# A change to a kernel

A Trainium2 kernel in raw Bass. Each change is traced through the code before it is run; then its result is given, and at the end why.

## The inputs

From the reference program:

~~~python
D_MODEL = 1024
BATCH = 1
SEQ = 256
DEPTH = 2
DEC_BATCH = 8
DEC_SEQ = 1
PAST_LEN = 2048
PAGE_SIZE = 128
MIX_WIDTH = D_MODEL
HG_WIDTH = MIX_WIDTH // 2
HG_HEADS = 4
HG_DK = HG_WIDTH // HG_HEADS
HG_DV = HG_DK
POOL_WIDTH = MIX_WIDTH - HG_WIDTH
POOL_WINDOWS = (2, 4, 8, 16)
POOL_GROUPS = len(POOL_WINDOWS)
POOL_GROUP_W = POOL_WIDTH // POOL_GROUPS
POOL_BUF = max(POOL_WINDOWS) - 1
IN_WIDTH = 4 * HG_WIDTH + POOL_WIDTH
CHUNK = 64
D_FF = 2816
N_EXPERTS = 8
TOP_K = 2
D_FF_E = 1408
N_DENSE = (DEPTH + 1) // 2
N_MOE = DEPTH // 2
EPS = 1e-6
kernel_name = "hgrn2_pool_hybrid_decoder_step"
_drawn_inputs = setup_inputs
def setup_inputs(seed: int = 0) -> dict:
    key = jax.random.key(seed)
    ks = jax.random.split(key, 24)
    f32 = jnp.float32
    def nrm(k, shape, scale):
        return jax.random.normal(k, shape, f32) * scale
    return {
        "x_prompt": nrm(ks[0], (BATCH, SEQ, D_MODEL), 1.0),
        "x_sample": nrm(ks[1], (DEC_BATCH, DEC_SEQ, D_MODEL), 1.0),
        "state_hgrn": nrm(ks[2], (DEPTH, DEC_BATCH, HG_HEADS, HG_DK, HG_DV), 0.5),
        "state_pool": nrm(ks[3], (DEPTH, DEC_BATCH, POOL_BUF, POOL_WIDTH), 1.0),
        "lb_logits": nrm(ks[4], (DEPTH, HG_WIDTH), 0.5),
        "norm_mix": 1.0 + nrm(ks[5], (DEPTH, D_MODEL), 0.02),
        "w_in": nrm(ks[6], (DEPTH, D_MODEL, IN_WIDTH), D_MODEL ** -0.5),
        "w_o": nrm(ks[7], (DEPTH, MIX_WIDTH, D_MODEL), MIX_WIDTH ** -0.5),
        "hg_norm": 1.0 + nrm(ks[8], (DEPTH, HG_WIDTH), 0.02),
        "pool_w": nrm(ks[9], (DEPTH, POOL_GROUPS, POOL_GROUP_W, POOL_GROUP_W), POOL_GROUP_W ** -0.5),
        "pool_scale": 1.0 + nrm(ks[10], (DEPTH, POOL_WIDTH), 0.1),
        "norm_ffn": 1.0 + nrm(ks[11], (DEPTH, D_MODEL), 0.02),
        "ffn_w_gate": nrm(ks[12], (N_DENSE, D_MODEL, D_FF), D_MODEL ** -0.5),
        "ffn_w_up": nrm(ks[13], (N_DENSE, D_MODEL, D_FF), D_MODEL ** -0.5),
        "ffn_w_down": nrm(ks[14], (N_DENSE, D_FF, D_MODEL), D_FF ** -0.5),
        "router": nrm(ks[15], (N_MOE, D_MODEL, N_EXPERTS), D_MODEL ** -0.5),
        "moe_w_gate": nrm(ks[16], (N_MOE, N_EXPERTS, D_MODEL, D_FF_E), D_MODEL ** -0.5),
        "moe_w_up": nrm(ks[17], (N_MOE, N_EXPERTS, D_MODEL, D_FF_E), D_MODEL ** -0.5),
        "moe_w_down": nrm(ks[18], (N_MOE, N_EXPERTS, D_FF_E, D_MODEL), D_FF_E ** -0.5),
        "norm_final": 1.0 + nrm(ks[19], (D_MODEL,), 0.02),
    }
def setup_inputs(seed=0):
    import zlib
    import numpy as np
    out = dict(_drawn_inputs(seed))
    spreads = {}
    factors = {'hg_norm': 4.005, 'norm_final': 8.009, 'norm_ffn': 3.549}
    for name, (base, spread) in spreads.items():
        noise = np.random.default_rng([zlib.crc32(name.encode()), seed]).standard_normal(out[name].shape)
        drawn = base * np.exp(spread * noise) if base else spread * noise
        out[name] = __import__('jax').numpy.asarray(drawn.astype(out[name].dtype))
    for name, factor in factors.items():
        out[name] = (out[name] * factor).astype(out[name].dtype)
    return out
~~~

## The kernel

This version passes the check below. Parts that the changes do not touch are left out, as marked.

~~~python
import concourse.bass as bass
from concourse import mybir
from contextlib import ExitStack
D_MODEL = 1024
SEQ = 256
DEC = 8
DEPTH = 2
T = SEQ + DEC
KT = D_MODEL // 128
HEADS = 4
HG_WIDTH = HEADS * 128
IN_WIDTH = 5 * HG_WIDTH
POOL_BUF = 15
WINDOWS = (2, 4, 8, 16)
D_FF = 2816
FT = D_FF // 128
N_EXPERTS = 8
# ... lines 18 to 20 left out
CAP = 128
# ... lines 22 to 33 left out
V_MIX, V_FFN, V_FINAL, V_LB, V_HG, V_POOL = 0, 16, 32, 40, 48, 56
V_COLS = 64
RING = 4
PASSES = []
# ... lines 38 to 42 left out
PASS = {p[0]: p for p in PASSES}
GROUPS = (1, 0, 4, 3, 2)
IN0 = [PASS["in0"][1], PASS["in1"][1]]
WO0 = [PASS["out0"][1], PASS["out1"][1]]
GU0 = PASS["ffn_up0"][1]
# ... lines 48 to 54 left out
def build_program(nc, a, o):
# ... lines 56 to 61 left out
    ds = bass.ds
    ctx = ExitStack()
    with ctx:
        def sb(name, shape, dt=f32):
            return ctx.enter_context(nc.sbuf_tensor("sb_" + name, shape, dt))
        def sem(name):
            return ctx.enter_context(nc.semaphore(name))
# ... lines 69 to 71 left out
        before = consts[:, C_BEFORE:C_BEFORE + 128]
        iota = consts[:, C_IOTA:C_IOTA + 128]
        corr = consts[:, C_CORR:C_CORR + 4 * PAD].rearrange("p (g t) -> p g t", g=4)
        pick = consts[:, C_PICK:C_PICK + 4 * DEC].rearrange("p (g b) -> p g b", g=4)
        xT = sb("xT", [128, KT, T])
        vecs = sb("vecs", [128, V_COLS])
        lbound = sb("lbound", [128, DEPTH, HEADS])
        lspan = sb("lspan", [128, DEPTH, HEADS])
        lb_tmp = sb("lb_tmp", [128, 4, HEADS])
        eps = sb("eps", [128, 1])
        root = sb("root", [128, T])
        rstd = sb("rstd", [128, T])
        pool_w = sb("pool_w", [128, 4, 128])
        sample_kq = sb("sample_kq", [128, HEADS, DEC])
# ... lines 86 to 91 stand in the diff
        w_lo = [sb(f"w_lo{i}", [128, FE, 128], f32r) for i in range(RING)]
        router = sb("router", [128, KT, N_EXPERTS])
        logits = sb("logits", [128, 3, N_EXPERTS])
        rank = sb("rank", [128, 3, N_EXPERTS])
        first = sb("first", [128, 3, N_EXPERTS])
        second = sb("second", [128, 3, N_EXPERTS])
        chosen = sb("chosen", [128, 3, N_EXPERTS])
        picked = sb("picked", [128, 3, N_EXPERTS])
        picked_2 = sb("picked_2", [128, 3, N_EXPERTS])
        logit_rows = sb("logit_rows", [N_EXPERTS, T])
        rstd_tok = sb("rstd_tok", [128, 3])
        tops = sb("tops", [128, 4, 3])
        gates = sb("gates", [128, 3, N_EXPERTS])
        gate_parts = sb("gate_parts", [128, 3, N_EXPERTS, 2], f32r)
        slot = sb("slot", [128, 3, N_EXPERTS])
        over = sb("over", [128, 3, N_EXPERTS])
        slot_gate = sb("slot_gate", [128, N_EXPERTS])
        longest = sb("longest", [128, 1])
        longest_i = sb("longest_i", [128, 1], i32)
        arena_base = (nc.sbuf_base + 31) // 32 * 32
        arena_end = nc.sbuf_usable_end
        def at(name, shape, offset, dt=f32):
            size = 4
            for n in shape[1:]:
                size *= n
            assert arena_base + offset + size <= arena_end, (name, arena_base + offset + size - arena_end)
# ... lines 118 to 127 stand in the diff
        mix_lo = at("mix_lo", [128, KT, T], 58624, f32r)
# ... lines 129 to 142 stand in the diff
        segments = at("segments", [128, HEADS, SEQ], 109440)
        hg_tmp = at("hg_tmp", [128, HEADS, T], 80512)
        new_state = at("new_state", [128, HEADS, 128], 117632)
        pool_tail = at("pool_tail", [POOL_BUF + DEC, HG_WIDTH], 119680)
        v_rows = at("v_rows", [DEC, HG_WIDTH], 119680)
        square_w = at("square_w", [128, KT, T], 71552)
        square = at("square", [128, KT, T], 84736)
        ffn_hi = at("ffn_hi", [128, FT, T], 33280, f32r)
        ffn_lo = at("ffn_lo", [128, FT, T], 56512, f32r)
# ... lines 152 to 154 left out
        packed = at("packed", [128, N_EXPERTS, 2, KT * CAP], 0, f32r)
        slot_hot = at("slot_hot", [128, N_EXPERTS, T], 65536, f32r)
        act_e = at("act_e", [128, D_FF_E], 73984)
        hid_hi = at("hid_hi", [128, FE, CAP], 79616, f32r)
# ... lines 159 to 168 stand in the diff
        gate_w_all = at("gate_w_all", [128, KT, 128], 8448)
        up_w_all = at("up_w_all", [128, KT, 128], 12544)
        down_w_all = at("down_w_all", [128, D_MODEL], 16640)
# ... lines 172 to 178 left out
        v_saved = nc.dram_tensor("v_saved", (DEPTH, DEC * HG_WIDTH), f32).ap()
# ... lines 180 to 184 left out
        hi_done = sem("hi_done"); lo_done = sem("lo_done"); unit_used = sem("unit_used"); bank_read = sem("bank_read")
# ... lines 186 to 190 left out
        sig_done = sem("sig_done"); q_gated = sem("q_gated"); forget_done = sem("forget_done"); keys_done = sem("keys_done")
        g_gated = sem("g_gated"); logf_done = sem("logf_done"); decay_done = sem("decay_done"); segments_set = sem("segments_set")
        scores_zeroed = sem("scores_zeroed"); diff_done = sem("diff_done"); diff_exp = sem("diff_exp"); sided_done = sem("sided_done")
# ... lines 194 to 200 stand in the diff
        hgo_squared = sem("hgo_squared"); hgo_summed = sem("hgo_summed"); hgo_rooted = sem("hgo_rooted"); hgo_rstd = sem("hgo_rstd")
        hgo_scaled = sem("hgo_scaled"); mix_hi_done = sem("mix_hi_done"); mix_lo_done = sem("mix_lo_done")
        pads_zeroed = sem("pads_zeroed"); windowed = sem("windowed"); past_summed = sem("past_summed"); past_copied = sem("past_copied"); past_added = sem("past_added")
# ... lines 204 to 222 left out
        def unit_source(name, it, s):
            layer = int(name[-1])
            units = {"in": a["in_units"], "out": a["out_units"], "ffn_up": a["up_units"], "ffn_down": a["down_units"]}[name[:-1]][layer]
            return units[ds(RING * it + s, 1)].rearrange("a p k n -> p (a k) n")
        def wait_x(eng, version, kt):
            if version == 0:
                eng.wait_ge(x_in[kt // 2], 16)
            elif version in (1, 3):
                eng.wait_ge(bank_read, WO0[(version - 1) // 2] + kt + 1)
            else:
                eng.wait_ge(bank_read, DN0 + 2 * kt + 2)
# ... lines 234 to 253 left out
        def _(sp):
            for i in range(KT // 2):
                sp.dma_start(xT[:, 2 * i:2 * i + 2, :], a["x_cols"][:, 2 * i:2 * i + 2, :]).then_inc(x_in[i], 16)
            def load_state(layer):
                for i in range(4):
                    sp.dma_start(state[:, 2 * i:2 * i + 2, :, :], a["state_cols"][layer, :, 2 * i:2 * i + 2, :, :]).then_inc(state_in, 16)
            for name, n0, units, kts in PASSES:
                def load(it, s, check=True):
                    if check:
                        sp.wait_ge(lo_done, n0 + 4 * it + s - 3)
                    sp.dma_start(raw[s][:, 0:kts, :], unit_source(name, it, s)).then_inc(raw_full[s], 16)
                first = 0
                if n0 == 0:
                    load(0, 1, check=False)
                    sp.dma_start(consts[:, 0:C_BEFORE], a["consts"][:, 0:C_BEFORE]).then_inc(consts_in, 16)
                    load(0, 2, check=False)
# ... lines 270 to 276 stand in the diff
                    sp.dma_start(router[:, :, :], a["router_cols"]).then_inc(router_in, 16)
                    first = 2
                if name[:2] == "in":
# ... lines 280 to 285 stand in the diff
                            load(it, s)
                if name == "ffn_up0":
                    sp.wait_ge(state_out, 16)
                    load_state(1)
# ... lines 290 to 319 left out
            with sp.If(n_rows > CAP):
                sp.wait_ge(scattered, 8)
                sp.dma_start(h_all[:, :, :].rearrange("p k t -> p (k t)"), h_saved).then_inc(all_in, 16)
                with sp.Fori(0, N_EXPERTS) as e:
                    with sp.Fori(0, FE) as f:
                        n = e * FE + f
                        sp.wait_ge(all_added, n * KT + KT)
                        for dst, name in ((gate_w_all, "moe_w_gate"), (up_w_all, "moe_w_up")):
                            sp.dma_start(dst[:, :, :], a[name][0][ds(e, 1), :, ds(f * 128, 128)].rearrange("a (k p) n -> p (a k) n", p=128)).then_inc(all_w, 16)
                        sp.dma_start(down_w_all[:, :], a["moe_w_down"][0][ds(e, 1), ds(f * 128, 128), :].rearrange("a p n -> p (a n)")).then_inc(all_w, 16)
# ... lines 330 to 335 left out
        def _(gp):
            gp.memset(eps[:, :], EPS).then_inc(eps_set, 1)
            gp.memset(logits[:, :, :], 0.0).then_inc(logits_zeroed, 1)
            for n, (to, of, width, squares, sums) in enumerate(((0, 2, 2, 2, 0), (4, 6, 2, 4, 0), (0, 4, 2, 4, 2), (0, 1, 1, 4, 3))):
# ... lines 340 to 342 left out
                gp.tensor_tensor(square[:, to:to + width, :], square[:, to:to + width, :], square[:, of:of + width, :], ALU.add).then_inc(squared, 1)
            gp.dma_start(o["new_pool_sample"][:, :, 0:POOL_BUF - 1, :], a["state_pool"][:, :, 1:POOL_BUF, :]).then_inc(shift_out, 16)
            def square_tile(version, out, kt):
                if kt == 0:
                    gp.wait_ge(summed, version)
                wait_x(gp, version, kt)
                n = SQUARED[version] + 2 * kt
                dst = out[:, kt, :] if kt == 0 else out[:, 1 + kt % 2, :]
                gp.tensor_tensor(dst, xT[:, kt, :], xT[:, kt, :], ALU.mult).then_inc(squared, 1)
                if kt:
                    gp.wait_ge(squared, n)
                    gp.tensor_tensor(out[:, 0, :], out[:, 0, :], dst, ALU.add).then_inc(squared, 1)
            def square_x(version, out):
                for kt in range(KT):
                    square_tile(version, out, kt)
            for layer in range(DEPTH):
                L = layer
                gp.wait_ge(unit_used, IN0[L] + 1)
# ... lines 361 to 366 left out
                gp.tensor_scalar(keys[:, :, :], proj[:, 1, :, :], -1.0, 1.0, ALU.mult, ALU.add).then_inc(keys_done, 1)
# ... lines 368 to 371 left out
                for j, half in enumerate(LEVELS + (SEG,)):
# ... lines 373 to 377 left out
                    n = HEADS * SEQ // (2 * half)
                    gp.tensor_tensor(d[:, :, 0:width], b[:, :, 0:width],
                                     b[:, :, half - 1:half].broadcast_to([128, n, width]), ALU.subtract).then_inc(diff_done, 1)
                gp.wait_ge(sided_done, 16 * L + 14)
                gp.tensor_tensor(diff[0][:, :, SEG:SEQ], decay[:, :, SEG:SEQ],
                                 decay[:, :, SEQ - 1:SEQ].broadcast_to([128, HEADS, SEG]), ALU.subtract).then_inc(end_diff, 1)
                gp.wait_ge(end_exp, 2 * (L + 1))
                gp.wait_ge(sided_done, 16 * (L + 1))
                gp.tensor_tensor(kdec[:, :, 0:SEG], sided[1][:, :, 0:SEG], diff[0][:, :, 0:1].broadcast_to([128, HEADS, SEG]), ALU.mult).then_inc(kdec_done, 1)
                gp.tensor_tensor(kdec[:, :, SEG:SEQ], keys[:, :, SEG:SEQ], diff[0][:, :, SEG:SEQ], ALU.mult).then_inc(kdec_done, 1)
# ... lines 388 to 423 stand in the diff
                gp.wait_ge(tail_squared, kt + 1)
                if kt > 1:
                    gp.wait_ge(tail_summed, kt - 1)
                gp.tensor_tensor(square_f[:, 0, :], square_f[:, 0, :], square_f[:, kt, :], ALU.add).then_inc(tail_summed, 1)
        @block.scalar
        def _(act):
            act.dma_start(vecs[:, :], a["vecs"]).then_inc(vecs_in, 16)
            act.dma_start(raw[0][:, 0:KT, :], unit_source("in0", 0, 0)).then_inc(raw_full[0], 16)
            def split(s, k, n, kts, guard=True):
                act.wait_ge(raw_full[s], 16 * (k + 1))
                if guard:
                    act.wait_ge(unit_used, n - 3)
                act.activation(w_hi[s][:, 0:kts, :], raw[s][:, 0:kts, :], ACT.Copy).then_inc(hi_done, 1)
            def weight_pass(name, body, unroll=False, peel=False):
                i = [p[0] for p in PASSES].index(name)
                _, n0, units, kts = PASSES[i]
# ... lines 440 to 453 left out
                first = 0
# ... lines 455 to 465 left out
                if n0 == 0 or peel:
                    step(0, False)
                    first = 1
# ... lines 469 to 475 left out
            def scale_x(version, kt):
                col = (V_MIX, V_FFN, V_MIX + KT)[version]
                wait_x(act, version, kt)
                tile = lambda t: t[:, kt, :] if isinstance(kt, int) else t[:, ds(kt, 1), :].rearrange("p a t -> p (a t)")
                gain = vecs[:, col + kt:col + kt + 1] if isinstance(kt, int) else vecs[:, ds(col + kt, 1)]
                act.activation(tile(act_hi), tile(xT), ACT.Copy, scale=gain).then_inc(norm_hi, 1)
            def inverse_root(nth, b=4):
                act.preload_act_table(ACT.Ln)
                act.wait_ge(summed, nth + 1)
                act.activation(root[:, :], bank[b][:, 0:T], ACT.Ln, scale=1.0 / D_MODEL, bias=eps[:, :]).then_inc(rooted, 1)
                act.wait_ge(rooted, nth + 1)
                act.activation(rstd[:, :], root[:, :], ACT.Exp, scale=-0.5).then_inc(rstd_done, 1)
            act.wait_ge(eps_set, 1)
            for layer in range(DEPTH):
                L = layer
                if layer:
                    inverse_root(2)
                def mixer_step(it, s):
# ... lines 494 to 497 left out
                    if (it, s) == (1, 0):
                        act.wait_ge(bank_read, IN0[L] + 4)
                        act.activation(proj[:, 1, :, :], proj[:, 1, :, :], ACT.Sigmoid).then_inc(sig_done, 1)
                        act.preload_act_table(ACT.Ln)
# ... lines 502 to 511 stand in the diff
                    if (it, s) == (2, 2):
                        act.wait_ge(past_summed, L + 1)
                        act.activation(past_sums[:, :, :], bank[7][:, 0:4 * DEC].rearrange("p (g b) -> p g b", g=4), ACT.Copy).then_inc(past_copied, 1)
# ... lines 515 to 517 left out
                    if (it, s) == (4, 1):
                        act.wait_ge(sampled, 5 * (L + 1))
                        act.activation(sample_sums[:, :, :, :].rearrange("p a h b -> p (a h b)"), bank[2][:, SIDE.start:BESIDE.stop], ACT.Copy).then_inc(sums_copied, 1)
                        put(14)
                        put(15)
# ... lines 523 to 534 stand in the diff
                    src = bank[4 + i % 4][:, :].rearrange("p (h t) -> p h t", h=HEADS)
                    if i == 16:
                        act.activation(scores_x[:, :, :], src, ACT.Copy).then_inc(scores_put, 1)
# ... lines 538 to 540 left out
                    for s0 in range(0, SEG, 2 * half):
                        t = slice(s0 + half, s0 + 2 * half)
                        done = act.activation(scores[s0:s0 + half, i % 2, :, t], src[s0:s0 + half, :, t], ACT.Copy)
                    done.then_inc(scores_put, 1)
                def exp_level(j):
# ... lines 546 to 549 left out
                    act.activation(d[:, :, 0:half], d[:, :, 0:half], ACT.Exp, scale=-1.0).then_inc(diff_exp, 1)
# ... lines 551 to 554 left out
                def round_pool(g):
                    act.wait_ge(pool_mapped, 4 * L + g + 1)
                    act.activation(mix_hi[:, 4 + g, :], bank[g][:, 0:T], ACT.Copy,
                                   scale=vecs[:, V_POOL + 4 * L + g:V_POOL + 4 * L + g + 1]).then_inc(pool_hi, 1)
                def square_heads(k, src):
                    act.activation(hgo_sq[:, :, HG_SUMS[k][2]], src, ACT.Square).then_inc(hgo_squared, 1)
                round_pool(0)
                round_pool(1)
                for i in range(2):
                    act.wait_ge(v_turned, 2 * L + i + 1)
                    act.activation(values[:, i, :], bank[4 + i][:, :], ACT.Copy).then_inc(v_copied, 1)
                act.wait_ge(rows_turned, L + 1)
# ... lines 567 to 572 stand in the diff
                square_heads(1, bank[7][:, :].rearrange("p (h t) -> p h t", h=HEADS))
                act.wait_ge(sample_done, 2 * (L + 1))
                square_heads(2, sample_o[:, :, :])
                for k, (n, cols, tok) in enumerate(HG_SUMS):
                    act.wait_ge(hgo_summed, 3 * L + k + 1)
                    act.activation(hg_rstd[:, :, tok], bank[n][:, cols].rearrange("p (h t) -> p h t", h=HEADS), ACT.Ln, scale=1.0 / 128,
                                   bias=eps[:, :]).then_inc(hgo_rooted, 1)
                for k, (_, _, tok) in enumerate(HG_SUMS):
                    act.wait_ge(hgo_rooted, 3 * L + k + 1)
                    act.activation(hg_rstd[:, :, tok], hg_rstd[:, :, tok], ACT.Exp, scale=-0.5).then_inc(hgo_rstd, 1)
                for h in range(HEADS):
                    act.wait_ge(hgo_scaled, 16 * L + 12 + h + 1)
                    act.activation(mix_hi[:, h, :], hg_tmp[:, h, :], ACT.Copy).then_inc(mix_hi_done, 1)
                for i in range(2):
                    act.wait_ge(kdec_turned, 2 * L + i + 1)
                    act.activation(kdecT[:, i, :], bank[6 + i][:, :], ACT.Copy).then_inc(kdec_copied, 1)
                def copy_final():
                    act.wait_ge(final_state, L + 1)
                    act.activation(new_state[:, :, :], bank[6][:, :].rearrange("p (h v) -> p h v", h=HEADS), ACT.Copy).then_inc(final_copied, 1)
                def copy_tail():
                    act.wait_ge(tail_turned, L + 1)
                    act.wait_ge(v_out, 16 * (L + 1))
                    act.activation(pool_tail[:, :], bank[7][0:POOL_BUF + DEC, :], ACT.Copy).then_inc(tail_copied, 1)
# ... lines 596 to 604 stand in the diff
                    if 4 * it + s and L == 0:
# ... lines 606 to 613 stand in the diff
                    inverse_root(1, 7)
                    def ffn_step(it, s):
                        if s == 0 and isinstance(it, int) and it == 0:
# ... lines 617 to 624 stand in the diff
                                act.wait_ge(ffn_lo_done, 2 * it + i - 1)
                            act.activation(gate_act[i][:, :], gate_in[i][:, :], ACT.Silu).then_inc(gate_done, 1)
                        else:
                            act.wait_ge(ffn_mult, 2 * it + i + 1)
                            act.activation(ffn_hi[:, ds(2 * it + i, 1), :].rearrange("p a t -> p (a t)"), gate_act[i][:, :], ACT.Copy).then_inc(ffn_hi_done, 1)
                    weight_pass("ffn_up0", ffn_step, peel=True)
                    ffn_step(FT // 2, 0)
# ... lines 632 to 635 left out
            def split_e(j, kts_cols, turn=None):
                u = j if turn is None else HEAD_UNITS + TURN_UNITS * turn + j
                wait_raw(act, j, turn)
                if turn is None and j < SPLIT_RING:
                    act.wait_ge(unit_used, LAST_UNIT)
                else:
                    act.wait_ge(moe_used, u - SPLIT_RING + 1)
                act.activation(w_hi[u % SPLIT_RING][:, 0:kts_cols, :], raw_e[raw_slot(j, turn)][:, 0:kts_cols, :], ACT.Copy).then_inc(moe_hi, 1)
            def round_packed(n):
                q, d = n // 4, n % 4
                act.wait_ge(gathered, n + 1)
                act.activation(packed[:, 2 * q:2 * q + 2, 0, 256 * d:256 * (d + 1)].rearrange("p e (d s) -> p e d s", d=2),
                               bank[gather_bank(n)][:, :].rearrange("p (d e s) -> p e d s", d=2, e=2), ACT.Copy).then_inc(packed_hi, 1)
# ... lines 649 to 654 left out
            for i, (_, rows) in enumerate(TOKEN_TILES):
                for c in range(2):
                    act.wait_ge(h_turned, 2 * i + c + 1)
                    act.activation(h_hi[0:rows, i, 512 * c:512 * (c + 1)], bank[(0, 1, 2, 3, 4, 6)[2 * i + c]][0:rows, :], ACT.Copy, scale=rstd_tok[0:rows, i:i + 1]).then_inc(h_hi_done, 1)
            act.wait_ge(route, GAP)
            act.activation(tops[:, 1, :], tops[:, 1, :], ACT.Exp).then_inc(route_exp, 1)
            act.wait_ge(state_out, 32)
            def silu_gate(e, u):
# ... lines 663 to 665 left out
                for p, (c0, width) in enumerate(PIECES):
                    act.activation(act_e[:, c0:c0 + width], bank[p][:, 0:width], ACT.Silu).then_inc(gate_silu, 1)
            def round_hidden(e):
                for p, (c0, width) in enumerate(PIECES):
                    act.wait_ge(hid_turned, 3 * e + p + 1)
                    act.activation(hid_hi[:, c0 // 128:(c0 + width) // 128, :], bank[3 + p][:, 0:width].rearrange("p (a b) -> p a b", b=128), ACT.Copy).then_inc(hid_hi_done, 1)
            def round_result(e, u):
                act.wait_ge(moe_used, u)
                for c in range(2):
                    act.activation(packed[:, ds(e, 1), 0, 512 * c:512 * (c + 1)].rearrange("p a n -> p (a n)"), bank[6 + c][:, :], ACT.Copy,
                                   scale=slot_gate[:, ds(e, 1)]).then_inc(y_hi_done, 1)
            for n in range(4):
                round_packed(n)
            for j in range(2, HEAD_UNITS + LOAD_AHEAD):
# ... lines 680 to 684 left out
                if 0 <= at < N_EXPERTS:
# ... lines 686 to 688 left out
                    act.activation(slot_hot[:, at, :], bank[3 + (at + 1) % 2][:, 0:T], ACT.Copy).then_inc(hot_copied, 1)
# ... lines 690 to 734 left out
        def _(dve):
# ... lines 736 to 742 left out
            def lower_bounds():
                dve.wait_ge(lb_exp, 1)
                dve.tensor_tensor(top, e0, e1, ALU.add).then_inc(lb_step, 1)
# ... lines 746 to 751 left out
                dve.tensor_tensor(top, e0, e1, ALU.add).then_inc(lb_step, 1)
# ... lines 753 to 756 left out
                dve.tensor_scalar(lspan[:, :, :], lbound[:, :, :], -1.0, 1.0, ALU.mult, ALU.add).then_inc(lb_step, 1)
# ... lines 758 to 760 left out
            def weight_pass(name, body, unroll=False):
                i = [p[0] for p in PASSES].index(name)
                _, n0, units, kts = PASSES[i]
# ... lines 764 to 791 left out
            def scale_x(version, kt):
                col = (V_MIX, V_FFN, V_MIX + KT)[version]
                dve.wait_ge(norm_hi, KT * version + kt + 1)
                tile = lambda t: t[:, kt, :] if isinstance(kt, int) else t[:, ds(kt, 1), :].rearrange("p a t -> p (a t)")
                gain = vecs[:, col + kt:col + kt + 1] if isinstance(kt, int) else vecs[:, ds(col + kt, 1)]
                dve.scalar_tensor_tensor(tile(act_lo), tile(xT), gain, tile(act_hi).bitcast(f32), ALU.mult, ALU.subtract).then_inc(norm_lo, 1)
            for layer in range(DEPTH):
                L = layer
                def mixer_step(it, s):
# ... lines 801 to 805 left out
                        take(2 * m + 1)
                    if L == 0 and it == 0 and s < 2:
# ... lines 808 to 814 stand in the diff
                    if (it, s) == (1, 3):
                        dve.wait_ge(logf_done, L + 1)
                        dve.wait_ge(segments_set, 2 * (L + 1))
                        dve.tensor_tensor_scan(decay[:, :, :].rearrange("p h t -> p (h t)"), segments[:, :, :].rearrange("p h t -> p (h t)"),
                                               logf[:, :, :].rearrange("p h t -> p (h t)"), 0.0, ALU.mult, ALU.add).then_inc(decay_done, 1)
# ... lines 820 to 825 left out
                    for r in range(3) if L == 0 and (it, s) == (0, 2) else (s,):
                        dve.wait_ge(unit_used, IN0[L] + 4 * it + r + 1)
                        dve.wait_ge(rstd_done, (1, 3)[L])
                        out = proj[:, GROUPS[it], r, :] if GROUPS[it] < 4 else up[:, r, PAD:]
# ... lines 830 to 839 stand in the diff
                        dve.tensor_tensor(sample_qf[:, :, :], proj[:, 0, :, SEQ:T], proj[:, 1, :, SEQ:T], ALU.mult).then_inc(qf_done, 1)
                        dve.wait_ge(keys_done, L + 1)
                        dve.tensor_tensor(sample_kq[:, :, :], keys[:, :, SEQ:T], proj[:, 0, :, SEQ:T], ALU.mult).then_inc(kq_done, 1)
                    if it == 4 and s < 3:
                        if s == 0:
                            dve.wait_ge(bank_read, IN0[L] + 12)
                            dve.wait_ge(pads_zeroed, L + 1)
                        for j in ((0,), (1, 2), (3,))[s]:
# ... lines 848 to 852 left out
                            dve.tensor_tensor(dst[:, j:, lo:PAD + SEQ], src[:, j:, lo:PAD + SEQ],
                                              src[:, j:, lo - back:PAD + SEQ - back], ALU.add).then_inc(windowed, 1)
                    if (it, s) == (4, 2):
# ... lines 856 to 860 left out
                        for g in range(4):
                            w = (win_a, win_b)[g % 2]
                            dve.tensor_tensor(w[:, g, PAD + SEQ:], past_sums[:, g, :], up[:, g, PAD + SEQ:], ALU.add).then_inc(past_added, 1)
                def side(j):
# ... lines 865 to 867 left out
                    if j >= 2:
                        dve.wait_ge(scored, 17 * L + 2 * j)
                    if j == 0:
                        dve.wait_ge(keys_done, L + 1)
                        dve.wait_ge(q_gated, L + 1)
# ... lines 873 to 878 left out
                def take(i):
                    dve.wait_ge(scored, 17 * L + i + 1)
# ... lines 881 to 887 left out
                    dve.copy_predicated(scores[:, i % 2, :, :], mask.unsqueeze(1).broadcast_to([128, HEADS, SEG]), src).then_inc(scores_taken, 1)
                def scale_heads(src, tok):
                    for h in range(HEADS):
                        dve.scalar_tensor_tensor(hg_tmp[:, h, tok], src[:, h, :], vecs[:, V_HG + 4 * L + h:V_HG + 4 * L + h + 1],
                                                 proj[:, 3, h, tok], ALU.mult, ALU.mult).then_inc(hgo_scaled, 1)
# ... lines 893 to 898 left out
                vs = proj[:, 2, :, SEQ:T]
                dve.wait_ge(bank_read, IN0[L] + 20)
                dve.tensor_tensor(sample_o[:, :, :], sample_sums[:, 1, :, :], vs, ALU.mult).then_inc(sample_done, 1)
                dve.wait_ge(sample_done, 2 * L + 1)
                dve.tensor_tensor(sample_o[:, :, :], sample_sums[:, 0, :, :], sample_o[:, :, :], ALU.add).then_inc(sample_done, 1)
# ... lines 904 to 911 stand in the diff
                rest_of_pool(2)
                rest_of_pool(3)
# ... lines 914 to 916 left out
                scale_heads(bank[7][:, :].rearrange("p (h t) -> p h t", h=HEADS), slice(SEG, SEQ))
                dve.wait_ge(hgo_rstd, 3 * (L + 1))
                dve.wait_ge(hgo_scaled, 16 * L + 12)
                for h in range(HEADS):
                    dve.tensor_tensor(hg_tmp[:, h, :], hg_tmp[:, h, :], hg_rstd[:, h, :], ALU.mult).then_inc(hgo_scaled, 1)
# ... lines 922 to 927 left out
                def out_step(it, s):
                    kt = 4 * it + s
                    dve.wait_ge(unit_used, WO0[L] + kt + 1)
                    dve.tensor_tensor(xT[:, kt, :], bank[s][:, 0:T], xT[:, kt, :], ALU.add).then_inc(bank_read, 1)
# ... lines 932 to 936 left out
                if layer == 0:
                    scale_x(1, KT - 1)
                    def ffn_step(it, s):
                        i = s // 2
                        n = GU0 + 4 * it + s
                        dve.wait_ge(unit_used, n + 1)
                        out = (gate_in, up_in)[s % 2][i]
                        dve.wait_ge(rstd_done, 2)
                        dve.tensor_tensor(out[:, :], bank[s][:, 0:T], rstd[:, :], ALU.mult).then_inc(bank_read, 1)
                        if s % 2:
# ... lines 947 to 953 stand in the diff
                            dve.wait_ge(unit_used, DN0 + 4 * it + s + 1)
                            col = xT[:, ds(2 * it + s // 2, 1), :].rearrange("p a t -> p (a t)") if not isinstance(it, int) else xT[:, 2 * it + s // 2, :]
                            dve.tensor_tensor(col, bank[s - 1][:, 0:T], col, ALU.add).then_inc(bank_read, 2)
# ... lines 957 to 965 left out
            def rest_of_tokens(n):
# ... lines 967 to 969 left out
                dve.scalar_tensor_tensor(h_lo[0:rows, i, 512 * c:512 * (c + 1)], bank[(0, 1, 2, 3, 4, 6)[n]][0:rows, :], rstd_tok[0:rows, i:i + 1],
                                         h_hi[0:rows, i, 512 * c:512 * (c + 1)].bitcast(f32), ALU.mult, ALU.subtract).then_inc(h_lo_done, 1)
# ... lines 972 to 993 left out
            own = logits[:, :, :].unsqueeze(3).broadcast_to(wide)
            lower = consts[:, C_LOWER:C_LOWER + 64].unsqueeze(1).broadcast_to([128, 3, 64])
# ... lines 996 to 999 left out
            step_of(dve.tensor_tensor(greater[:, :, :, :], greater[:, :, :, :], equal[:, :, :, :], ALU.add))
            step_of(dve.tensor_reduce(rank[:, :, :], greater[:, :, :, :], AX.X, ALU.add))
            step_of(dve.tensor_single_scalar(first[:, :, :], rank[:, :, :], 0.0, ALU.is_equal), last=False)
            step_of(dve.tensor_single_scalar(chosen[:, :, :], rank[:, :, :], 2.0, ALU.is_lt))
            assert steps[0] == CHOSEN, steps[0]
            step_of(dve.tensor_single_scalar(second[:, :, :], rank[:, :, :], 1.0, ALU.is_equal))
            step_of(dve.tensor_tensor(picked[:, :, :], logits[:, :, :], first[:, :, :], ALU.mult), last=False)
# ... lines 1007 to 1013 stand in the diff
            flat = slot[0:ROWS, :, :].rearrange("p i e -> p (i e)")
# ... lines 1015 to 1020 stand in the diff
                    dve.tensor_tensor(token_hot[0:rows, i, e0:e1, :], iota[0:rows, :].unsqueeze(1).broadcast_to(shape),
                                      slot[0:rows, i, e0:e1].unsqueeze(2).broadcast_to(shape), ALU.is_equal).then_inc(hot, 1)
            mark_slots(0, 2)
# ... lines 1024 to 1027 left out
            step_of(dve.tensor_scalar(tops[:, 2, :], tops[:, 1, :], 1.0, None, ALU.add))
# ... lines 1029 to 1031 left out
            step_of(dve.tensor_tensor(gates[:, :, :], first[:, :, :], tops[:, 2, :].unsqueeze(2).broadcast_to(per), ALU.mult), last=False)
            step_of(dve.tensor_tensor(second[:, :, :], second[:, :, :], tops[:, 3, :].unsqueeze(2).broadcast_to(per), ALU.mult))
# ... lines 1034 to 1040 left out
            dve.wait_ge(unit_used, LAST_UNIT)
# ... lines 1042 to 1049 left out
            def rest_of_hidden(e):
                for p, (c0, width) in enumerate(PIECES):
                    dve.wait_ge(hid_hi_done, 3 * e + p + 1)
                    ks = slice(c0 // 128, (c0 + width) // 128)
                    dve.tensor_tensor(hid_lo[:, ks, :], bank[3 + p][:, 0:width].rearrange("p (a b) -> p a b", b=128), hid_hi[:, ks, :].bitcast(f32), ALU.subtract).then_inc(hid_lo_done, 1)
            def rest_of_result(e):
                for c in range(2):
                    dve.wait_ge(y_hi_done, 2 * e + c + 1)
                    hi, lo = (packed[:, ds(e, 1), half, 512 * c:512 * (c + 1)].rearrange("p a n -> p (a n)") for half in range(2))
                    dve.scalar_tensor_tensor(lo, bank[6 + c][:, :], slot_gate[:, ds(e, 1)], hi.bitcast(f32), ALU.mult, ALU.subtract).then_inc(y_lo_done, 1)
            for j in range(2, HEAD_UNITS + LOAD_AHEAD):
# ... lines 1061 to 1064 left out
                if j == 3:
                    dve.wait_ge(gate_slots, 1)
                    dve.tensor_reduce(slot_gate[:, :], bank[5][:, 0:2 * N_EXPERTS].rearrange("p (e s) -> p e s", s=2), AX.X, ALU.add).then_inc(y_lo_done, 1)
# ... lines 1068 to 1137 left out
        def _(pe):
# ... lines 1139 to 1141 left out
            def weight_pass(name, hi, lo, part=(0, None), between=None, operand=None):
                _, n0, units, kts = PASS[name]
# ... lines 1144 to 1166 left out
                first = part[0]
# ... lines 1168 to 1569 left out
~~~

## The check

Each version is built for the chip and then run in the instruction-level simulator with its race detector on. The run must end, and the outputs must be finite and agree with the reference within bounds. A version can fail by a data race, a semaphore race, a deadlock, NaN or inf, wrong values, a read of memory that it has not written, or a refusal by the build. The simulator fills memory that was never written with NaN and refuses most reads of bytes that still belong to an earlier tile.

## Change 1, to the kernel above

~~~diff
--- before.py
+++ after.py
@@ -86,6 +86,7 @@
         sample_qf = sb("sample_qf", [128, HEADS, DEC])
         sample_sums = sb("sample_sums", [128, 2, HEADS, DEC])
         past_sums = sb("past_sums", [128, 4, DEC])
+        sample_f = sb("sample_f", [128, HEADS, DEC])
         sample_o = sb("sample_o", [128, HEADS, DEC])
         raw = [sb(f"raw{i}", [128, FE, 128]) for i in range(RING)]
         w_hi = [sb(f"w_hi{i}", [128, FE, 128], f32r) for i in range(RING)]
@@ -118,10 +119,10 @@
             return nc.alloc_sbuf_tensor_at("at_" + name, shape, dt, offset=arena_base + offset)
         act_hi = at("act_hi", [128, KT, T], 0, f32r)
         act_lo = at("act_lo", [128, KT, T], 8448, f32r)
-        values = at("values", [128, 2, HG_WIDTH], 0)
-        kdecT = at("kdecT", [128, 2, HG_WIDTH], 4096)
-        hg_rstd = at("hg_rstd", [128, HEADS, T], 8192)
-        hgo_sq = at("hgo_sq", [128, HEADS, T], 12416)
+        values = at("values", [128, 2, HG_WIDTH], 93056)
+        kdecT = at("kdecT", [128, 2, HG_WIDTH], 97152)
+        hg_rstd = at("hg_rstd", [128, HEADS, T], 101248)
+        hgo_sq = at("hgo_sq", [128, HEADS, T], 105472)
         state = at("state", [128, DEC, HEADS, 128], 16896)
         proj = at("proj", [128, 4, HEADS, T], 33280)
         mix_hi = at("mix_hi", [128, KT, T], 50176, f32r)
@@ -129,14 +130,13 @@
         up = at("up", [128, 4, PAD + T], 67072)
         win_a = at("win_a", [128, 4, PAD + T], 71552)
         win_b = at("win_b", [128, 4, PAD + T], 76032)
-        sig = at("sig", [128, HEADS, T], 80512)
         keys = at("keys", [128, HEADS, T], 84736)
         logf = at("logf", [128, HEADS, SEQ], 88960)
         kdec = at("kdec", [128, HEADS, SEQ], 88960)
         decay = at("decay", [128, HEADS, SEQ], 93056)
         diff = [at(f"diff{i}", [128, HEADS, SEQ], 97152 + 4096 * i) for i in range(2)]
         sided = [at(f"sided{i}", [128, HEADS, SEQ], 105344 + 4096 * i) for i in range(2)]
-        v_all = at("v_all", [128, DEC, HEADS, 128], 97152)
+        v_all = [at(f"v_all{i}", [128, DEC, HEADS, 128], (99776, 0)[i]) for i in range(DEPTH)]
         scores = at("scores", [128, 2, HEADS, SEG], 113536)
         scores_x = at("scores_x", [128, HEADS, SEG], 117632)
         pool_past = at("pool_past", [DEC * POOL_BUF, HG_WIDTH], 119680)
@@ -159,10 +159,10 @@
         hid_lo = at("hid_lo", [128, FE, CAP], 85248, f32r)
         raw_e = raw + [at(f"raw_e{i}", [128, FE, 128], 90880 + 5632 * i) for i in range(RAW_RING - RING)]
         square_m = at("square_m", [128, KT, T], 33280)
-        h_hi = at("h_hi", [128, 3, D_MODEL], 80000, f32r)
+        h_hi = at("h_hi", [128, 3, D_MODEL], 93056, f32r)
         scaled_m = at("scaled_m", [128, KT, T], 71552)
-        h_lo = at("h_lo", [128, 3, D_MODEL], 92288, f32r)
-        token_hot = at("token_hot", [128, 3, N_EXPERTS, CAP], 104576, f32r)
+        h_lo = at("h_lo", [128, 3, D_MODEL], 105344, f32r)
+        token_hot = at("token_hot", [128, 3, N_EXPERTS, CAP], 80000, f32r)
         greater = at("greater", [128, 3, N_EXPERTS, N_EXPERTS], 41728)
         equal = at("equal", [128, 3, N_EXPERTS, N_EXPERTS], 42496)
         h_all = at("h_all", [128, KT, T], 0)
@@ -194,7 +194,7 @@
         scored = sem("scored"); scores_taken = sem("scores_taken"); scores_put = sem("scores_put")
         kq_done = sem("kq_done"); qf_done = sem("qf_done"); sampled = sem("sampled"); outer_done = sem("outer_done"); sample_done = sem("sample_done"); sums_copied = sem("sums_copied")
         v_turned = sem("v_turned"); v_copied = sem("v_copied")
-        rows_turned = sem("rows_turned"); rows_copied = sem("rows_copied"); v_out = sem("v_out"); v_in = sem("v_in"); state_decayed = sem("state_decayed"); state_done = sem("state_done"); state_out = sem("state_out")
+        rows_turned = sem("rows_turned"); rows_copied = sem("rows_copied"); v_out = sem("v_out"); v_in = sem("v_in"); f_kept = sem("f_kept"); state_decayed = sem("state_decayed"); state_done = sem("state_done"); state_out = sem("state_out")
         attended = sem("attended")
         end_exp = sem("end_exp"); end_diff = sem("end_diff"); kdec_done = sem("kdec_done"); kdec_turned = sem("kdec_turned"); kdec_copied = sem("kdec_copied")
         final_state = sem("final_state"); final_copied = sem("final_copied"); final_out = sem("final_out")
@@ -270,7 +270,6 @@
                     load(0, 3, check=False)
                     for s in range(RING):
                         load(1, s)
-                    load_state(0)
                     sp.dma_start(consts[:, C_BEFORE:], a["consts"][:, C_BEFORE:]).then_inc(tables_in, 16)
                     sp.dma_start(pool_past[:, :], a["state_pool"][0].rearrange("b r c -> (b r) c")).then_inc(past_in, 16)
                     sp.dma_start(pool_w[:, :, :], a["pool_w_cols"][0]).then_inc(pool_w_in, 16)
@@ -280,6 +279,8 @@
                     for it in range(first, units // RING):
                         for s in range(RING):
                             load(it, s)
+                        if n0 == 0 and it == first:
+                            load_state(0)
                 else:
                     with sp.Fori(first, units // RING) as it:
                         for s in range(RING):
@@ -388,36 +389,61 @@
                 gp.wait_ge(rows_copied, L + 1)
                 gp.dma_start(v_saved[ds(L, 1), :], v_rows[:, :]).then_inc(v_out, 16)
                 gp.wait_ge(v_out, 16 * (L + 1))
-                gp.wait_ge(scored, 17 * (L + 1))
-                gp.wait_ge(kdec_done, 2 * (L + 1))
-                gp.dma_start(v_all[:, :, :, :].rearrange("p b h v -> p (b h v)"), v_saved[ds(L, 1), :].broadcast_to([128, DEC * HG_WIDTH])).then_inc(v_in, 16)
-                gp.wait_ge(sampled, 5 * (L + 1))
-                for b in range(DEC):
-                    fs = proj[:, 1, :, SEQ + b:SEQ + b + 1].broadcast_to([128, HEADS, 128])
+                def spread_rows():
+                    gp.dma_start(v_all[L][:, :, :, :].rearrange("p b h v -> p (b h v)"), v_saved[ds(L, 1), :].broadcast_to([128, DEC * HG_WIDTH])).then_inc(v_in, 16)
+                def multiply_rows(b):
+                    gp.wait_ge(v_in, 16 * (L + 1))
+                    ks = keys[:, :, SEQ + b:SEQ + b + 1].broadcast_to([128, HEADS, 128])
+                    gp.tensor_tensor(v_all[L][:, b, :, :], v_all[L][:, b, :, :], ks, ALU.mult).then_inc(outer_done, 1)
+                def decay_state(b):
+                    fs = sample_f[:, :, b:b + 1].broadcast_to([128, HEADS, 128])
                     gp.tensor_tensor(state[:, b, :, :], state[:, b, :, :], fs, ALU.mult).then_inc(state_decayed, 1)
-                def update_state(b):
+                def add_rows(b):
                     gp.wait_ge(outer_done, 8 * L + b + 1)
                     gp.wait_ge(state_decayed, 8 * L + b + 1)
-                    gp.tensor_tensor(state[:, b, :, :], v_all[:, b, :, :], state[:, b, :, :], ALU.add).then_inc(state_done, 1)
-                version, out = ((1, square_w), (3, square_m))[L]
-                for kt, bs in enumerate(((0, 1), (2,), (3,), (4,), (5, 6), (7,), (), ())):
-                    square_tile(version, out, kt)
-                    for b in bs:
-                        update_state(b)
-                gp.wait_ge(state_done, 8 * (L + 1))
-                gp.dma_start(o["new_hgrn_sample"][layer], state[:, :, :, :]).then_inc(state_out, 16)
+                    gp.tensor_tensor(state[:, b, :, :], v_all[L][:, b, :, :], state[:, b, :, :], ALU.add).then_inc(state_done, 1)
+                def put_state():
+                    gp.wait_ge(state_done, 8 * (L + 1))
+                    gp.dma_start(o["new_hgrn_sample"][L], state[:, :, :, :]).then_inc(state_out, 16)
+                gp.wait_ge(sampled, 5 * (L + 1))
+                gp.wait_ge(f_kept, L + 1)
+                if L == 0:
+                    square_x(1, square_w)
+                else:
+                    spread_rows()
+                    for b in range(DEC // 2):
+                        decay_state(b)
+                    for kt in range(KT):
+                        square_tile(3, square_m, kt)
+                        if 1 <= kt < 5:
+                            add_rows(kt - 1)
+                    for b in range(DEC // 2, DEC):
+                        decay_state(b)
+                        add_rows(b)
+                    put_state()
                 gp.wait_ge(tail_copied, L + 1)
                 gp.dma_start(o["new_pool_prompt"][layer, 0], pool_tail[0:POOL_BUF, :]).then_inc(tail_out, 16)
                 gp.dma_start(o["new_pool_sample"][layer, :, POOL_BUF - 1, :], pool_tail[POOL_BUF:, :]).then_inc(tail_out, 16)
                 gp.wait_ge(final_copied, L + 1)
                 gp.dma_start(o["new_hgrn_prompt"][layer], new_state[:, :, :]).then_inc(final_out, 16)
                 if layer == 0:
-                    with gp.Fori(0, FT // 2) as it:
+                    def rest_of_hidden(it):
                         for i in range(2):
                             gp.wait_ge(ffn_hi_done, 2 * it + i + 1)
                             at_ft = ds(2 * it + i, 1)
                             gp.tensor_tensor(ffn_lo[:, at_ft, :].rearrange("p a t -> p (a t)"), gate_act[i][:, :],
                                              ffn_hi[:, at_ft, :].rearrange("p a t -> p (a t)").bitcast(f32), ALU.subtract).then_inc(ffn_lo_done, 1)
+                    gp.wait_ge(unit_used, GU0 + 1)
+                    spread_rows()
+                    rest_of_hidden(0)
+                    for b in range(DEC):
+                        multiply_rows(b)
+                        decay_state(b)
+                        add_rows(b)
+                        rest_of_hidden(b + 1)
+                    put_state()
+                    with gp.Fori(DEC + 1, FT // 2) as it:
+                        rest_of_hidden(it)
                     square_x(2, square)
             gp.wait_ge(shift_out, 16)
             for kt in range(1, KT - 2):
@@ -502,10 +528,10 @@
                     if (it, s) == (1, 2):
                         act.wait_ge(forget_done, 4 * (L + 1))
                         act.activation(logf[:, :, :], proj[:, 1, :, 0:SEQ], ACT.Ln).then_inc(logf_done, 1)
-                        act.preload_act_table(ACT.Sigmoid)
+                        act.preload_act_table(ACT.Silu)
                     if (it, s) == (2, 0):
                         act.wait_ge(bank_read, IN0[L] + 8)
-                        act.activation(sig[:, :, :], proj[:, 0, :, :], ACT.Sigmoid).then_inc(sig_done, 1)
+                        act.activation(proj[:, 0, :, :], proj[:, 0, :, :], ACT.Silu).then_inc(q_gated, 1)
                         act.preload_act_table(ACT.Exp)
                     if (it, s) in ACT_LEVELS:
                         exp_level(ACT_LEVELS[(it, s)])
@@ -523,12 +549,12 @@
                         act.wait_ge(end_diff, L + 1)
                         act.activation(diff[0][:, :, SEG:SEQ], diff[0][:, :, SEG:SEQ], ACT.Exp, scale=-1.0).then_inc(end_exp, 1)
                         act.activation(diff[0][:, :, 0:1], decay[:, :, SEQ - 1:SEQ], ACT.Exp).then_inc(end_exp, 1)
-                        act.preload_act_table(ACT.Sigmoid)
+                        act.preload_act_table(ACT.Silu)
                     if (it, s) == (4, 2):
                         put(16)
                         act.wait_ge(bank_read, IN0[L] + 16)
-                        act.wait_ge(q_gated, L + 1)
-                        act.activation(sig[:, :, :], proj[:, 3, :, :], ACT.Sigmoid).then_inc(sig_done, 1)
+                        act.activation(proj[:, 3, :, :], proj[:, 3, :, :], ACT.Silu).then_inc(g_gated, 1)
+                        act.activation(sample_f[:, :, :], proj[:, 1, :, SEQ:T], ACT.Copy).then_inc(f_kept, 1)
                         act.preload_act_table(ACT.Ln)
                 def put(i):
                     act.wait_ge(scored, 17 * L + i + 1)
@@ -567,6 +593,7 @@
                 act.activation(v_rows[:, :], bank[7][0:DEC, :], ACT.Copy).then_inc(rows_copied, 1)
                 round_pool(2)
                 round_pool(3)
+                act.wait_ge(kdec_done, 2 * (L + 1))
                 act.wait_ge(attended, 2 * L + 1)
                 square_heads(0, bank[6][:, :].rearrange("p (h t) -> p h t", h=HEADS))
                 act.wait_ge(attended, 2 * L + 2)
@@ -596,9 +623,8 @@
                 def multiply_kv(b):
                     act.wait_ge(v_in, 16 * (L + 1))
                     for h in range(HEADS):
-                        done = act.activation(v_all[:, b, h, :], v_all[:, b, h, :], ACT.Copy, scale=keys[:, h, SEQ + b:SEQ + b + 1])
+                        done = act.activation(v_all[L][:, b, h, :], v_all[L][:, b, h, :], ACT.Copy, scale=keys[:, h, SEQ + b:SEQ + b + 1])
                     done.then_inc(outer_done, 1)
-                STATE_STEPS = ((), (), (0, 1), (2, 3), (4, 5), (6,), (7,), ())
                 def out_step(it, s):
                     if (it, s) == (0, 1):
                         copy_final()
@@ -606,8 +632,8 @@
                         scale_x(1, 4 * it + s - 1)
                     if (it, s) == (0, 2):
                         copy_tail()
-                    for b in STATE_STEPS[4 * it + s]:
-                        multiply_kv(b)
+                    if L:
+                        multiply_kv(4 * it + s)
                 weight_pass(f"out{L}", out_step, unroll=True)
                 if layer == 0:
                     scale_x(1, KT - 1)
@@ -617,8 +643,6 @@
                             return
                         it, s = (it, s - 1) if s else (it - 1, RING - 1)
                         i = s // 2
-                        if isinstance(it, int) and it == 0:
-                            act.wait_ge(state_done, DEC)
                         if s % 2 == 0:
                             act.wait_ge(bank_read, GU0 + 4 * it + s + 1)
                             if not (isinstance(it, int) and it == 0):
@@ -808,7 +832,7 @@
                         return
                     if (it, s) == (1, 1):
                         dve.wait_ge(lb_step, 11)
-                        dve.wait_ge(sig_done, 3 * L + 1)
+                        dve.wait_ge(sig_done, L + 1)
                         for h in range(HEADS):
                             dve.tensor_scalar(proj[:, 1, h, :], proj[:, 1, h, :], lspan[:, L, h:h + 1], lbound[:, L, h:h + 1],
                                               ALU.mult, ALU.add).then_inc(forget_done, 1)
@@ -830,10 +854,6 @@
                         dve.tensor_tensor(out, bank[in_bank(L, it, r)][:, 0:T], rstd[:, :], ALU.mult).then_inc(bank_read, 1)
                     if L == 0 and (it, s) == (0, 3):
                         lower_bounds()
-                    if (it, s) == (2, 0):
-                        dve.wait_ge(sig_done, 3 * L + 2)
-                        dve.wait_ge(bank_read, IN0[L] + 8)
-                        dve.tensor_tensor(proj[:, 0, :, :], proj[:, 0, :, :], sig[:, :, :], ALU.mult).then_inc(q_gated, 1)
                     if (it, s) == (2, 1):
                         dve.wait_ge(forget_done, 4 * (L + 1))
                         dve.wait_ge(q_gated, L + 1)
@@ -904,8 +924,6 @@
                 split(3, WO0[L] + 3, KT)
                 rest_of_pool(0)
                 rest_of_pool(1)
-                dve.wait_ge(sig_done, 3 * L + 3)
-                dve.tensor_tensor(proj[:, 3, :, :], proj[:, 3, :, :], sig[:, :, :], ALU.mult).then_inc(g_gated, 1)
                 dve.wait_ge(g_gated, L + 1)
                 dve.wait_ge(sample_done, 2 * (L + 1))
                 scale_heads(sample_o, slice(SEQ, T))
@@ -947,7 +965,6 @@
                             dve.wait_ge(gate_done, 2 * it + i + 1)
                             dve.wait_ge(bank_read, n + 1)
                             dve.tensor_tensor(gate_act[i][:, :], gate_act[i][:, :], up_in[i][:, :], ALU.mult).then_inc(ffn_mult, 1)
-                    dve.wait_ge(state_done, 2)
                     weight_pass("ffn_up0", ffn_step)
                     def down_step(it, s):
                         if s % 2:
@@ -1007,7 +1024,6 @@
             step_of(dve.tensor_tensor(picked_2[:, :, :], logits[:, :, :], second[:, :, :], ALU.mult))
             step_of(dve.tensor_reduce(tops[:, 0, :], picked[:, :, :], AX.X, ALU.add), last=False)
             step_of(dve.tensor_reduce(tops[:, 1, :], picked_2[:, :, :], AX.X, ALU.add))
-            dve.wait_ge(state_done, 2 * DEC)
             for n in range(4):
                 rest_of_tokens(n)
             dve.wait_ge(placed, 1)
@@ -1015,6 +1031,7 @@
             step_of(dve.scalar_tensor_tensor(flat, bank[7][0:ROWS, 0:24], 1.0, chosen[0:ROWS, :, :].rearrange("p i e -> p (i e)"), ALU.add, ALU.mult))
             step_of(dve.tensor_scalar(flat, flat, -1.0, None, ALU.add))
             step_of(dve.tensor_tensor(tops[:, 1, :], tops[:, 1, :], tops[:, 0, :], ALU.subtract), last=False)
+            dve.wait_ge(outer_done, 2 * DEC)
             def mark_slots(e0, e1):
                 for i, (_, rows) in enumerate(TOKEN_TILES):
                     shape = [rows, e1 - e0, CAP]
~~~

### Trace

1. Diff in order.
 - `sample_f`: 4·8·4 = 128 bytes more.
 - `values`, `kdecT`, `hg_rstd`, `hgo_sq` move from 0..16640 to 93056..109696.
 - `sig` goes. `v_all[0]` is 99776..116160, `v_all[1]` is 0..16384.
 - `h_hi` 93056..105344, `h_lo` 105344..117632, `token_hot` 80000..92288.
 - New semaphore `f_kept`. `load_state(0)` moves behind the loads of it=2.
 - GpSimd: layer 0's state update moves into ffn_up0; layer 1's is reordered; the `scored` and `kdec_done` waits go.
 - ScalarE: Silu in place for q and g, `sample_f` copy, new `kdec_done` wait, `multiply_kv` in layer 1 only, `state_done` wait gone.
 - VectorE: the two products with `sig` go, `sig_done` threshold is L+1, two `state_done` waits go, `outer_done` 16 is added.

2. Silu. ScalarE (2,0) waits `bank_read` IN0+8, the last unit of group 0, then rewrites `proj[:, 0]` and raises `q_gated`. VectorE (2,1) waits `q_gated` L+1. Could the two wait on each other? IN0+8 comes from VectorE step (1,3), so no. For g, (4,2) waits IN0+16, from step (3,3), and VectorE still has `wait_ge(g_gated, L + 1)` before `scale_heads`. Silu equals x times sigmoid. `sig_done` now rises once per layer, and the printed wait asks for 1, then 2. Any wait on it in unprinted lines cannot be read.

3. `sample_f`. ScalarE copies forget columns SEQ..T, final since `forget_done` 4(L+1) was awaited at (1,2). GpSimd waits `f_kept` L+1 before any decay. Layer 1 rewrites it; layer 0's last read is closed by `state_decayed` 8 in `add_rows(7)`, followed by `ffn_lo` work that later passes need. Ordered.

4. `load_state(0)`. Its last preceding load (2,3) waits `lo_done` 0+8+3−3 = 8. That needs weight splits. q exists only after unit 8, so sampling cannot have been required before then on the dependencies shown. Layer 1's load sits after ffn_up0's load loop and waits `state_out` 16: all 44 unit loads are issued beforehand, so the state store, which needs hidden blocks up to it=8 (unit 36), can be reached.

5. The moved mixer buffers.
 - `values` covers `decay` 93056..97152. Last readers are GpSimd's end difference (`end_diff`, awaited at (4,1)) and ScalarE's own Exp. Earlier level differences carry `diff_done` and precede the exponentials.
 - `hgo_sq` 105472..109696 covers nearly all of sided0 and 256 bytes of sided1; `hg_rstd` covers diff1 and 128 bytes of sided0. Could GpSimd still read sided1 or diff0? The new `act.wait_ge(kdec_done, 2 * (L + 1))` stands before `square_heads(0)`. TensorE's score reads are closed by `put(16)`, `scored` 17(L+1).
 - `kdecT` over diff0 is behind the same wait, so turning the first half early does no harm.

6. `v_all[0]`, 99776..116160. It overlaps `kdecT`, `hg_rstd`, `hgo_sq`, 2624 bytes of `scores` (113536..117632), and bytes of `diff`, `sided` and `segments`. `spread_rows()` waits `unit_used` GU0+1. TensorE's matmuls complete in program order, per the Trainium skill's tensor engine page, so all layer-0 attention is finished. VectorE's reads of `hg_rstd` lead through `hgo_scaled` and `mix_hi` into out0. `new_state` at 117632 is clear.
 Does layer 1 rely on zeros left in `scores`? `put` writes only off-diagonal blocks and `copy_predicated` only masked places, so the rest must be zero. The line raising `scores_zeroed` is left out. If it ran once, layer 1 would be wrong; the neighbouring `pads_zeroed` and `segments_set` are waited per layer. Open risk, not shown to fail.

7. ffn_up0 on GpSimd. it=0 first, then b=0..7 gives it=1..8, then `Fori(9, 11)` gives 9 and 10: eleven in all. b=0: `multiply_rows` waits `v_in` 16, raises `outer_done` 1; `decay_state` raises `state_decayed` 1; `add_rows` waits both at 1. b=4 asks 5; b=7 asks 8; `put_state` asks `state_done` 8, then stores. Of GpSimd's counts, ScalarE here waits only `ffn_lo_done` 2·it+i−1, and GpSimd's state work needs nothing later from ScalarE. No cycle.

8. The removed ffn waits. ScalarE's `state_done` 8 guarded `ffn_hi` over `proj`; decay now reads `sample_f`. `keys` 84736..88960 is read until b=7; `ffn_lo` ends at 79744, and `square_x(2, square)` follows on GpSimd after `state_done` 8. The gate buffers' addresses are left out. The old VectorE wait was `state_done` 2, rows 97152..101248 of the old `v_all`; two gate sets of three take 6336 bytes, and a base of 93440 would end exactly at 99776, the new start. That is consistent, though unseen.

9. `v_all[1]` at 0 covers `act_hi` and `act_lo`. `rows_copied` needs the v rows turned, and v is group 2, the last input group, so units 1..20 are used. `spread_rows` is then safe. ScalarE makes b=0..7 in the eight out1 steps; `outer_done` reaches 16. GpSimd adds b=0..3 at kt=1..4, asking 9..12, then b=4..7, asking 13..16. Square tile kt needs only `bank_read` WO0+kt+1. `square_m` tiles 0..2 lie over q, whereas decay uses `sample_f`. The later `packed` rounding at 0 waits `state_out` 32, hence `state_done` 16. Two engines raise `outer_done`, yet ScalarE's first increment follows `v_in` 32, after all of layer 0's.

10. The MoE buffers. `token_hot` lies over `keys`, which `multiply_kv` reads; the new `outer_done` 16 wait precedes `mark_slots`. `h_hi` and `h_lo` lie over `values`, `kdecT`, `hg_rstd`, `hgo_sq` and `scores`, all consumed before the out1 matmuls end, and `h_turned` comes from TensorE later. They do not touch `v_all[1]`, layer 1's copy, so dropping `state_done` 16 is sound. `scaled_m` ends exactly at 80000.
 `raw_e0` is 90880..96512 and now meets the last 1408 bytes of `token_hot`; it met `h_hi` and `h_lo` before. `token_hot` also feeds the slot gates, and presumably the turned copies. The load waits are left out, so whether they follow those last reads is not visible.

11. Space and legality. Nothing ends beyond `pool_tail`, 121728. GpSimd's new operands are all SBUF fp32. DMA into `v_all` still waits `v_out`, since placing two DMAs on one queue would not order the second's read after the first's write of the same bytes.

12. Every printed removal has a replacement wait, a moved address or, with `sig`, no buffer left to guard. The riskiest new access is the row broadcast into `v_all[0]` over attention buffers, closed by `gp.wait_ge(unit_used, GU0 + 1)`. Residual doubt lies in unprinted lines: the zeroing of `scores`, and `raw_e0` against `token_hot`, which would be a race. The forecast is a pass.

Verdict before the run: it passes the check (chance of passing: 73 in 100).

### Result

The version passed the check. It also gave the right result on a Trainium2 chip.

## Why change 1 passed

A near version failed with a data race:

~~~text
RaceCondition: Single-core race (core 0)
WRITE(at_hgo_sq_54) without proper synchronization with prior op READ(at_sided1_69) which is Pool instruction #27, but this WRITE is only synchronized with Pool instructions through #26.
Prior Instruction I-951 :  PL TensorTensor wait:S[sided_done]>=16 out=[dt.float32@at_kdec_64_set:[[1024, 128], [256, 4], [1, 128]]] in=[dt.float32@at_sided1_69_set:[[1024, 128], [256, 4], [1, 128]], dt.float32@at_diff0_66_set:[[1024, 128], [256, 4], [0, 128]]] op=AluOpType.mult  update:S[kdec_done]++1
[cut]
~~~

From that version to this one:

~~~diff
--- before.py
+++ after.py
@@ -594,4 +594,5 @@
                 round_pool(2)
                 round_pool(3)
+                act.wait_ge(kdec_done, 2 * (L + 1))
                 act.wait_ge(attended, 2 * L + 1)
                 square_heads(0, bank[6][:, :].rearrange("p (h t) -> p h t", h=HEADS))
~~~

The most exposed spot is the moved `hgo_sq`. It now spans 105472..109696, while `sided[1]` starts at 109440, so the last 256 bytes of the squares lie on head 0 of `sided[1]`. GpSimd reads those bytes in the first `kdec` product, after `sided_done` 16(L+1). `square_heads` on ScalarE writes them.

Without the added line, the printed waits between `round_pool(3)` and the squares are on `attended` and `sample_done`. Attention needs `scores` and `values`, not `kdec`, so neither shows that the product has finished reading.

The near version was refused for this pair: the write of `at_hgo_sq_54` against the read of `at_sided1_69` by I-951, Pool instruction #27, which raises `kdec_done`. The write was ordered with Pool only through #26.

The single line between the versions, `act.wait_ge(kdec_done, 2 * (L + 1))`, requires both `kdec` products to be complete before `square_heads(0)`. The squares follow it on ScalarE's in-order queue. In the earlier passing kernel, `hgo_sq` stood at 12416..16640, away from `sided`, so the address gave the protection.

The deciding rule comes from the code's addresses and waits and from the message: bytes reused by another engine need a wait that covers their last reader. That version passed the simulator and gave the right result on the chip.

The trace in hindsight. The forecast was right. Step 5 decided it: it found the 256-byte overlap with `sided[1]` and closed it with the added `kdec_done` wait, which is the near version's fault. Step 12 ranked the broadcast into `v_all[0]` as riskier.

One clause of step 9 is false as written: square tile kt does not need only `bank_read` WO0+kt+1, since `square_tile` also waits `summed` 3 at kt=0 and `squared` at later tiles; this did not change the forecast. Step 8's gate base of 93440 was a guess. Step 11's "Nothing ends beyond `pool_tail`, 121728" rested on left-out lines, since the length of `raw_e` is not printed. Steps 6 and 10 left open the zeroing of `scores` and `raw_e0` over `token_hot`; the pass shows right values and no reported race in this version, though the lines stay unseen.

To carry over. When a buffer in a hand-placed arena moves, compute its byte range against every buffer at the new place, including overlaps of a few hundred bytes. For each one, find a wait before the first write that covers the last reader, since a wait on a neighbouring chain such as `attended` may not.
